# A change to a kernel

A Trainium2 kernel in Tile. Each change is traced through the code before it is run; then its result is given, and at the end why.

## The inputs

From the reference program:

~~~python
D_MODEL = 2048
BATCH = 1
SEQ = 256
DEPTH = 1
CHUNK = 64
HEAD_DIM = 128
D_MIX = D_MODEL
W_A = 6 * HEAD_DIM
W_B = 6 * HEAD_DIM
N_POOL_GROUPS = 4
POOL_WINDOWS = (2, 4, 8, 16)
G_C = HEAD_DIM
W_C = N_POOL_GROUPS * G_C
D_IN_TOT = 3 * W_A + 2 * W_B + W_C
K_SHORT = 3
K_CONFORMER = 31
K_FFN = 3
D_FF = 5632
RMS_EPS = 1e-6
LN_EPS = 1e-5
kernel_name = "hybrid_conv_pool_streaming_trunk"
_drawn_inputs = setup_inputs
def setup_inputs(seed: int = 0) -> dict:
    key = jax.random.key(seed)
    ks = jax.random.split(key, 20)
    f32 = jnp.float32
    nrm = lambda k, shape, scale: jax.random.normal(k, shape, f32) * scale
    gain = lambda k, shape: 1.0 + 0.05 * jax.random.normal(k, shape, f32)
    return {
        "x": jax.random.normal(ks[0], (BATCH, SEQ, D_MODEL), f32),
        "norm_mix_pre": gain(ks[1], (DEPTH, D_MODEL)),
        "norm_mix_post": gain(ks[2], (DEPTH, D_MODEL)),
        "norm_ffn_pre": gain(ks[3], (DEPTH, D_MODEL)),
        "norm_ffn_post": gain(ks[4], (DEPTH, D_MODEL)),
        "w_in": nrm(ks[5], (DEPTH, D_MODEL, D_IN_TOT), D_MODEL ** -0.5),
        "conv_a_w": nrm(ks[6], (DEPTH, K_SHORT, W_A), K_SHORT ** -0.5),
        "conv_b_w": nrm(ks[7], (DEPTH, K_CONFORMER, W_B), K_CONFORMER ** -0.5),
        "conv_b_bias": nrm(ks[8], (DEPTH, W_B), 0.01),
        "ln_b_gain": gain(ks[9], (DEPTH, W_B)),
        "ln_b_bias": nrm(ks[10], (DEPTH, W_B), 0.01),
        "pool_w": nrm(ks[11], (DEPTH, N_POOL_GROUPS, G_C, G_C), G_C ** -0.5),
        "pool_scale": 1.0 + 0.1 * jax.random.normal(ks[12], (DEPTH, W_C), f32),
        "w_out": nrm(ks[13], (DEPTH, D_MIX, D_MODEL), D_MIX ** -0.5),
        "w_up": nrm(ks[14], (DEPTH, D_MODEL, 2 * D_FF), D_MODEL ** -0.5),
        "conv_ffn_w": nrm(ks[15], (DEPTH, K_FFN, 2 * D_FF), K_FFN ** -0.5),
        "conv_ffn_bias": nrm(ks[16], (DEPTH, 2 * D_FF), 0.01),
        "w_down": nrm(ks[17], (DEPTH, D_FF, D_MODEL), D_FF ** -0.5),
    }
def setup_inputs(seed=0):
    import zlib
    import numpy as np
    out = dict(_drawn_inputs(seed))
    spreads = {}
    factors = {'conv_b_bias': 6.861, 'ln_b_gain': 2.693, 'ln_b_bias': 22.232, 'conv_ffn_bias': 6.916}
    for name, (base, spread) in spreads.items():
        noise = np.random.default_rng([zlib.crc32(name.encode()), seed]).standard_normal(out[name].shape)
        drawn = base * np.exp(spread * noise) if base else spread * noise
        out[name] = __import__('jax').numpy.asarray(drawn.astype(out[name].dtype))
    for name, factor in factors.items():
        out[name] = (out[name] * factor).astype(out[name].dtype)
    return out
~~~

## The kernel

This version passes the check below.

~~~python
from contextlib import ExitStack
import concourse.bass as bass
import concourse.tile as tile
from concourse import mybir
from concourse.masks import make_identity
from concourse._compat import with_exitstack
F32 = mybir.dt.float32
F32R = mybir.dt.float32r
BF16 = mybir.dt.bfloat16
AF = mybir.ActivationFunctionType
ALU = mybir.AluOpType
P = 128
T = 256
D = 2048
KD = D // P
N_HEADS = 6
N_POOL = 4
K_B = 31
KF = 44
RMS_EPS = 1e-6
LN_EPS = 1e-5
WINDOWS = (2, 4, 8, 16)
_FIELDS = [
    ("g_mix", KD), ("g_post", KD), ("g_ffn", KD), ("ca", 3 * N_HEADS), ("cb", K_B * N_HEADS),
    ("cbb", N_HEADS), ("lng", N_HEADS), ("lnb", N_HEADS), ("ps", N_POOL), ("cf", 3 * 2 * KF),
    ("cfb", 2 * KF),
]
_AT, _n = {}, 0
for _name, _w in _FIELDS:
    _AT[_name] = _n
    _n += _w
NV = _n
GROUP_IN, GROUP_OUT, GROUP_UP = 4, 8, 8
IN_PAIRS = (
    [("head", i, (18 + i, 24 + i)) for i in range(N_HEADS)]
    + [("pool", g, (30 + g, 31 + g)) for g in range(0, N_POOL, 2)]
    + [
        x
        for i in range(0, N_HEADS, 2)
        for x in (
            ("cv", i, (6 + i, 12 + i)),
            ("cv", i + 1, (7 + i, 13 + i)),
            ("b", i, (i, i + 1)),
        )
    ]
)
IN_ORDER = [m for _, _, pair in IN_PAIRS for m in pair]
OUT_ORDER = [12, 13, 14, 15] + list(range(0, 12))
UP_ORDER = [x for j in range(KF) for x in (j, KF + j)]
NATURAL = list(range(KF))
AHEAD = 4
POOL_TAPS = 8
PACE = {"head": 5, "pool": 4, "cv": 4, "b": 5}
@with_exitstack
def trunk_kernel(ctx: ExitStack, tc, xt, vec, g_row, pool_w, w_in, w_out, w_up, w_down, out):
    nc = tc.nc
    const = ctx.enter_context(tc.tile_pool(name="const", bufs=1))
    units = ctx.enter_context(tc.tile_pool(name="units", bufs=5))
    psum = ctx.enter_context(tc.tile_pool(name="psum", bufs=6, space=bass.MemoryType.PSUM))
    psmall = ctx.enter_context(tc.tile_pool(name="psmall", bufs=2, space=bass.MemoryType.PSUM))
    stat = ctx.enter_context(tc.tile_pool(name="stat", bufs=2))
    stream = (
        [w_in[i] for i in range(68)]
        + [w_out[i] for i in range(32)]
        + [w_up[i] for i in range(176)]
        + [w_down[i] for i in range(88)]
    )
    raws, parts = {}, {}
    pinned, loading = [False], [True]
    def pin(ins, where=pinned):
        if where[0]:
            tc.keep_in_program_order(ins)
    def cut(pieces):
        n = 1024 // pieces
        return [slice(c * n, (c + 1) * n) for c in range(pieces)]
    def load(i, pieces=1):
        raws[i] = units.tile([P, 1024], F32, tag="raw", bufs=4, name=f"raw{i}")
        for s in cut(pieces):
            pin(nc.sync.dma_start(raws[i][:, s], stream[i][:, s]), loading)
    def split_hi(i, pieces=1):
        if i not in raws:
            load(i)
        hi = units.tile([P, 1024], F32R, tag="whi", name=f"whi{i}")
        lo = units.tile([P, 1024], F32R, tag="wlo", name=f"wlo{i}")
        parts[i] = (hi, lo)
        for s in cut(pieces):
            pin(nc.scalar.activation(hi[:, s], raws[i][:, s], AF.Copy))
    def split_lo(i, pieces=1):
        raw = raws.pop(i)
        hi, lo = parts[i]
        for s in cut(pieces):
            pin(nc.vector.tensor_tensor(
                lo[:, s], raw[:, s], hi[:, s].bitcast(F32), ALU.subtract
            ))
    done = [0]
    def ahead(i, fn=None):
        todo = range(done[0], min(i + AHEAD + 1, len(stream)))
        done[0] = max(done[0], todo.stop)
        for j in todo:
            split_hi(j)
            if fn:
                fn()
                fn = None
            split_lo(j)
        if fn:
            fn()
    background, late = [], []
    clock, closed = [0], [False]
    def run_background(n):
        while n > 0 and background and not closed[0]:
            background.pop(0)()
            n -= 1
    def later(n, fn):
        late.append((clock[0] + n, fn))
    def tick():
        clock[0] += 1
        due = [e for e in late if e[0] <= clock[0]]
        for e in due:
            late.remove(e)
            e[1]()
    def finish_background():
        while background or late:
            run_background(len(background))
            if late:
                late.pop(0)[1]()
    xT = const.tile([P, KD, T], F32, name="xT")
    vec_sb = const.tile([P, NV], F32, name="vec_sb")
    n_first = 3 * KD
    def load_x(k, n):
        src = xt[k // 4][:, (k % 4) * T : (k % 4 + n) * T]
        pin(nc.sync.dma_start(xT[:, k : k + n].rearrange("p k t -> p (k t)"), src), loading)
    load_x(0, 1)
    nc.scalar.dma_start(vec_sb[:, :n_first], vec[:, :n_first])
    load(0, 2)
    load_x(1, 1)
    for c in range(1, 4):
        load_x(2 * c, 2)
        load(c)
    idle = const.tile([P, P], BF16, name="idle")
    nc.vector.memset(idle, 0.0)
    table = const.tile([P, 1], F32, name="table")
    nc.scalar.activation(table, idle[:, :1], AF.Copy)
    def keep_busy(n):
        warm = psum.tile([P, 512], F32, tag="mm", name="warm")
        for _ in range(n):
            tc.keep_in_program_order(
                nc.tensor.matmul(
                    warm, idle, idle[:, None, :].to_broadcast([P, 4, P]), start=True, stop=True
                )
            )
    keep_busy(10)
    def v(name, i):
        return vec_sb[:, _AT[name] + i : _AT[name] + i + 1]
    ones = const.tile([P, P], F32, name="ones")
    nc.gpsimd.memset(ones, 1.0)
    ident = const.tile([P, P], F32, name="ident")
    make_identity(nc, ident)
    mhalf = const.tile([P, 2], F32, name="mhalf")
    nc.gpsimd.memset(mhalf, -0.5)
    def rsqrt(ssq, n, count, eps, name):
        m = stat.tile([P, n], F32, tag=f"m{n}", name=f"m_{name}")
        pin(nc.vector.tensor_scalar(m, ssq, 1.0 / count, eps, ALU.mult, ALU.add))
        r = stat.tile([P, n], F32, tag=f"r{n}", name=f"r_{name}")
        nc.gpsimd.tensor_tensor(r, m, mhalf[:, :n], ALU.pow)
        return r
    def squares_by_token(parts_, name):
        ps = psmall.tile([P, 512], F32, tag="small", name=f"ss_{name}")
        cols = [(t, o) for t in parts_ for o in range(0, t.shape[-1], T)]
        for h in range(2):
            for n, (t, o) in enumerate(cols):
                nc.tensor.matmul(
                    ps[:, h : h + 1], t[:, o + h * P : o + (h + 1) * P], ones[:, :1],
                    start=(n == 0), stop=(n == len(cols) - 1),
                )
        return ps[:, :2]
    def token_rsqrt(parts_, count, eps, name):
        return rsqrt(squares_by_token(parts_, name), 2, count, eps, name)
    def over_partitions(r, name):
        ps = psmall.tile([P, 512], F32, tag="small", name=f"bc_{name}")
        for h in range(2):
            nc.tensor.matmul(
                ps[:, h * P : (h + 1) * P], r[:, h : h + 1].to_broadcast([P, P]), ident,
                start=True, stop=True,
            )
        return ps[:, :T]
    def product(ps, w_hi, w_lo, h, first, last):
        terms = ((w_hi, h[:, 0]), (w_hi, h[:, 1]), (w_lo, h[:, 0]))
        for n, (w, x) in enumerate(terms):
            nc.tensor.matmul(
                ps, w, x, start=first and n == 0, stop=last and n == 2, skip_group_check=True
            )
    def bank(name):
        return psum.tile([P, 2, T], F32, tag="mm", name=name)
    def mm_column(u0, ps, ht, opens, order=NATURAL):
        for h in range(2):
            ahead(u0 + h)
            whi, wlo = parts.pop(u0 + h)
            for kk in range(8):
                k = 8 * h + kk
                c = slice(kk * P, (kk + 1) * P)
                product(ps, whi[:, c], wlo[:, c], ht[:, order[k]], opens and k == 0, k == KD - 1)
            tick()
    def mm_pair(u0, name, ht, order=NATURAL, between=None):
        ps = bank(name)
        mm_column(u0, ps[:, 0], ht, True, order)
        if between:
            between()
        mm_column(u0 + 2, ps[:, 1], ht, False, order)
        return ps
    def mm_group(u0, name, ht, n, before, order=NATURAL):
        pss = [bank(f"{name}{m}") for m in range(n // 2)]
        rows = 8 // n
        for u in range(KD // rows):
            for kk in range(rows):
                before(rows * u + kk)
            ahead(u0 + u)
            whi, wlo = parts.pop(u0 + u)
            for kk in range(rows):
                k = rows * u + kk
                for m in range(n):
                    c = slice((kk * n + m) * P, (kk * n + m + 1) * P)
                    product(
                        pss[m // 2][:, m % 2], whi[:, c], wlo[:, c], ht[:, order[k]],
                        k == 0 and m % 2 == 0, k == KD - 1,
                    )
            tick()
        return pss
    def twice(t):
        return t[:, None, :].to_broadcast([P, 2, T])
    with tc.tile_pool(name="mix", bufs=1) as mix, tc.tile_pool(name="mixt", bufs=2) as mixt:
        h1 = const.tile([P, KD, 2, T], F32R, tag="ht", name="h1")
        sum_x = mix.tile([P, 512], F32, tag="sum", name="sum_x")
        def square_sum(src, total, first, name):
            sq = total
            if not first:
                sq = mixt.tile([P, 512], F32, tag="sq", name=name)
            pin(nc.scalar.activation(sq, src, AF.Square))
            if not first:
                nc.gpsimd.tensor_tensor(total, total, sq, ALU.add)
        def two(t, kg):
            return t[:, 2 * kg : 2 * kg + 2].rearrange("p k t -> p (k t)")
        def make_hi(k, ht, gain):
            pin(nc.scalar.activation(ht[:, k, 0], xT[:, k], AF.Copy, scale=v(gain, k)))
        def make_lo(k, ht, gain):
            pin(nc.vector.scalar_tensor_tensor(
                ht[:, k, 1], xT[:, k], v(gain, k), ht[:, k, 0].bitcast(F32),
                ALU.mult, ALU.subtract,
            ))
        def start(k):
            make_hi(k, h1, "g_mix")
            make_lo(k, h1, "g_mix")
            if k == 0:
                split_hi(0, 2)
                split_lo(0, 2)
                done[0] = 1
            kg = k // 2
            if k % 2:
                if 0 < kg < 5:
                    load_x(2 * kg + 6, 2)
                square_sum(two(xT, kg), sum_x, kg == 0, f"sqx{kg}")
        first = mm_group(0, "in", h1, GROUP_IN, start)
        edge = mix.tile([P, N_POOL, 16], F32, name="edge")
        for g, w in enumerate(WINDOWS):
            for t in range(w - 1):
                nc.gpsimd.memset(edge[:, g, t : t + 1], float(w) / (t + 1))
        pin(nc.sync.dma_start(vec_sb[:, n_first:], vec[:, n_first:]), loading)
        pw_sb = mix.tile([P, N_POOL, P], F32, name="pw_sb")
        pin(nc.sync.dma_start(pw_sb, pool_w.rearrange("g c d -> c g d")), loading)
        loading[0] = False
        y_t = mix.tile([P, KD, 2, T], F32R, name="y_t")
        yo = mix.tile([P, KD, T], F32, name="yo")
        glu6 = mix.tile([P, N_HEADS, T], F32, name="glu6")
        acc6 = mix.tile([P, N_HEADS, 2, T], F32, name="acc6")
        accp = mix.tile([P, 2, T], F32, name="accp")
        stats = {}
        def token_scales():
            bc = over_partitions(stats["rx"], "x")
            r_bc = mix.tile([P, T], F32, name="r_bc")
            nc.scalar.activation(r_bc, bc, AF.Copy)
            rr_bc = mix.tile([P, T], F32, name="rr_bc")
            nc.scalar.activation(rr_bc, bc, AF.Square)
            stats["r"], stats["rr"] = r_bc, rr_bc
        def keep(k, y):
            nc.scalar.activation(y_t[:, k, 0], y, AF.Copy)
            nc.vector.tensor_tensor(y_t[:, k, 1], y, y_t[:, k, 0].bitcast(F32), ALU.subtract)
        def tmp(name):
            return mixt.tile([P, T], F32, tag="t", bufs=7, name=name)
        heads = {}
        def head_glu(i, ps):
            vg = mixt.tile([P, 2, T], F32, tag="vg", name=f"vg{i}")
            nc.vector.tensor_tensor(vg, ps, twice(stats["r"]), ALU.mult)
            nc.scalar.activation(vg[:, 1], vg[:, 1], AF.Sigmoid)
            glu = glu6[:, i]
            nc.gpsimd.tensor_tensor(glu, vg[:, 0], vg[:, 1], ALU.mult)
            acc = [acc6[:, i, j] for j in range(2)]
            cb = lambda s: v("cb", (K_B - 1 - s) * N_HEADS + i)
            nc.scalar.activation(acc[0], glu, AF.Identity, scale=cb(0), bias=v("cbb", i))
            nc.scalar.activation(acc[1], glu, AF.Copy, scale=cb(1))
            def tap(s):
                a, o = acc[s % 2], s - s % 2
                nc.vector.scalar_tensor_tensor(
                    a[:, o:], glu[:, : T - o], cb(s), a[:, o:], ALU.mult, ALU.add
                )
            def close():
                nc.gpsimd.tensor_tensor(
                    acc[0][:, 1:], acc[0][:, 1:], acc[1][:, : T - 1], ALU.add
                )
            ap = accp[:, i % 2]
            base = K_B - POOL_TAPS
            def pool_tap(s):
                if s == base:
                    nc.scalar.activation(ap, glu, AF.Copy, scale=cb(s))
                    return
                o = s - base
                p = tmp(f"p{i}_{s}")
                nc.scalar.activation(p[:, : T - o], glu[:, : T - o], AF.Copy, scale=cb(s))
                nc.gpsimd.tensor_tensor(ap[:, o:], ap[:, o:], p[:, : T - o], ALU.add)
            def pool_close():
                nc.gpsimd.tensor_tensor(
                    acc[1][:, base - 1 :], acc[1][:, base - 1 :], ap[:, : T - base + 1], ALU.add
                )
            def both(s):
                tap(s)
                if s - 2 < POOL_TAPS:
                    pool_tap(base + s - 2)
                if s - 2 == POOL_TAPS:
                    pool_close()
            for s in range(2, base):
                background.append(lambda s=s: both(s))
            background.append(close)
            heads[i] = acc
        def layer_norm():
            acc = [heads[i][0] for i in range(N_HEADS)]
            sq = [heads[i][1] for i in range(N_HEADS)]
            tot = [mix.tile([P, T], F32, name=f"lnt{j}") for j in range(2)]
            def mean():
                for i in range(1, N_HEADS):
                    a = acc[0] if i == 1 else tot[0]
                    nc.gpsimd.tensor_tensor(tot[0], a, acc[i], ALU.add)
                closed[0] = True
                later(2, mean_product)
            def mean_product():
                ps = psmall.tile([P, 512], F32, tag="small", name="ln_mean")
                nc.tensor.matmul(ps[:, :T], ones, tot[0], start=True, stop=True)
                mu = mix.tile([P, T], F32, name="mu")
                nc.scalar.activation(mu, ps[:, :T], AF.Copy, scale=1.0 / (N_HEADS * P))
                stats["mu"] = mu
                closed[0] = False
            def centre(i):
                nc.vector.tensor_tensor(acc[i], acc[i], stats["mu"], ALU.subtract)
                nc.scalar.activation(sq[i], acc[i], AF.Square)
                if i:
                    a = sq[0] if i == 1 else tot[1]
                    nc.gpsimd.tensor_tensor(tot[1], a, sq[i], ALU.add)
            def variance():
                closed[0] = True
                later(2, variance_product)
            def variance_product():
                stats["rl"] = token_rsqrt([tot[1]], N_HEADS * P, LN_EPS, "ln")
                later(1, spread)
            def spread():
                stats["ln"] = over_partitions(stats["rl"], "ln")
                closed[0] = False
            def finish(i):
                nc.vector.tensor_tensor(acc[i], acc[i], stats["ln"], ALU.mult)
                nc.scalar.activation(
                    acc[i], acc[i], AF.Silu, scale=v("lng", i), bias=v("lnb", i)
                )
                keep(N_HEADS + i, acc[i])
            background.append(mean)
            for i in range(N_HEADS):
                background.append(lambda i=i: centre(i))
            background.append(variance)
            for i in range(N_HEADS):
                background.append(lambda i=i: finish(i))
        def pool_group(g, u):
            w = WINDOWS[g]
            pad = 16
            up = mixt.tile([P, pad + T], F32, tag="up", name=f"up{g}")
            nc.gpsimd.memset(up[:, :pad], 0.0)
            nc.vector.tensor_tensor(up[:, pad:], u, stats["r"], ALU.mult)
            s, step, at = up, 1, 0
            while step < w:
                n = mixt.tile([P, pad + T], F32, tag="t", bufs=7, name=f"win{g}_{step}")
                at += step
                nc.gpsimd.tensor_tensor(
                    n[:, at:], s[:, at:], s[:, at - step : pad + T - step], ALU.add
                )
                s, step = n, 2 * step
            def close():
                nc.vector.tensor_tensor(
                    s[:, pad : pad + w - 1], s[:, pad : pad + w - 1], edge[:, g, : w - 1],
                    ALU.mult,
                )
                pooled = tmp(f"pooled{g}")
                nc.vector.scalar_tensor_tensor(
                    pooled, s[:, pad:], 1.0 / w, up[:, pad:], ALU.mult, ALU.subtract
                )
                later(2, lambda: product(pooled))
            def product(pooled):
                ps = psmall.tile([P, 512], F32, tag="small", name=f"pool{g}")
                nc.tensor.matmul(ps[:, :T], pw_sb[:, g], pooled, start=True, stop=True)
                k = 2 * N_HEADS + g
                nc.scalar.activation(y_t[:, k, 0], ps[:, :T], AF.Copy, scale=v("ps", g))
                nc.vector.scalar_tensor_tensor(
                    y_t[:, k, 1], ps[:, :T], v("ps", g), y_t[:, k, 0].bitcast(F32),
                    ALU.mult, ALU.subtract,
                )
            later(2, close)
        def short_conv(i, ps):
            ca = lambda k: v("ca", k * N_HEADS + i)
            cv = tmp(f"cv{i}")
            nc.vector.tensor_tensor(cv, ps[:, 0], stats["rr"], ALU.mult)
            nc.vector.tensor_tensor(cv, ps[:, 1], cv, ALU.mult)
            a = tmp(f"sa{i}")
            nc.scalar.activation(a, cv, AF.Copy, scale=ca(2))
            for s in (1, 2):
                nc.vector.scalar_tensor_tensor(
                    a[:, s:], cv[:, : T - s], ca(2 - s), a[:, s:], ALU.mult, ALU.add
                )
            stats[f"a{i}"] = a
        def short_gate(i, ps):
            br = mixt.tile([P, 2, T], F32, tag="vg", name=f"br{i}")
            nc.vector.tensor_tensor(br, ps, twice(stats["r"]), ALU.mult)
            for j in range(2):
                nc.gpsimd.tensor_tensor(br[:, j], br[:, j], stats.pop(f"a{i + j}"), ALU.mult)
                keep(i + j, br[:, j])
        def evacuate(kind, i, ps):
            if kind == "head":
                head_glu(i, ps)
                if i == N_HEADS - 1:
                    layer_norm()
            elif kind == "pool":
                for j in range(2):
                    pool_group(i + j, ps[:, j])
            elif kind == "cv":
                short_conv(i, ps)
            else:
                short_gate(i, ps)
        u0 = 8
        waiting = [(kind, i, ps) for (kind, i, _), ps in zip(IN_PAIRS, first)]
        def scales_a():
            stats["rx"] = token_rsqrt([sum_x], D, RMS_EPS, "x")
        later(1, scales_a)
        later(2, token_scales)
        def between(kind):
            while waiting:
                evacuate(*waiting.pop(0))
            run_background(PACE[kind])
        for kind, i, _ in IN_PAIRS[GROUP_IN // 2 :]:
            ps = mm_pair(u0, f"in_{kind}{i}", h1, between=lambda: between(kind))
            u0 += 4
            waiting.append((kind, i, ps))
            between(kind)
        sum_y = mix.tile([P, 2, T], F32, tag="sum", name="sum_y")
        last_sq = mix.tile([P, T], F32, name="last_sq")
        def out_tiles(m, ps, n=2):
            sq = sum_y
            if m:
                sq = mixt.tile([P, 2, T], F32, tag="sq", name=f"sqy{m}")
            nc.scalar.activation(sq[:, :n], ps[:, :n], AF.Square)
            if m:
                nc.gpsimd.tensor_tensor(sum_y[:, :n], sum_y[:, :n], sq[:, :n], ALU.add)
            for j in range(n):
                nc.scalar.activation(
                    yo[:, m + j], ps[:, j], AF.Copy, scale=v("g_post", m + j)
                )
        def mixing(k):
            if k == 9:
                finish_background()
            else:
                run_background(4)
        pss = mm_group(u0, "o", y_t, GROUP_OUT, mixing, OUT_ORDER)
        u0 += 16
        for n, ps in enumerate(pss):
            out_tiles(2 * n, ps)
        def most_squares():
            m = stat.tile([P, 2], F32, tag="m2y", name="m_y15")
            nc.vector.tensor_scalar(
                m, squares_by_token([sum_y.rearrange("p j t -> p (j t)")], "y15"),
                1.0 / D, RMS_EPS, ALU.mult, ALU.add,
            )
            stats["m_y"] = m
        for m in range(GROUP_OUT, KD - 2, 2):
            out_tiles(m, mm_pair(u0, f"o{m}", y_t, OUT_ORDER))
            u0 += 4
        ps = bank("o14")
        mm_column(u0, ps[:, 0], y_t, True, OUT_ORDER)
        out_tiles(KD - 2, ps, 1)
        later(1, most_squares)
        last = bank("o15")
        mm_column(u0 + 2, last[:, 0], y_t, True, OUT_ORDER)
        u0 += 4
        pinned[0] = True
        pin(nc.scalar.activation(last_sq, last[:, 0], AF.Square))
        m_y = stat.tile([P, 2], F32, tag="m2", name="m_y")
        ps = squares_by_token([last_sq], "y")
        pin(nc.vector.scalar_tensor_tensor(
            m_y, ps, 1.0 / D, stats["m_y"], ALU.mult, ALU.add
        ))
        r = stat.tile([P, 2], F32, tag="r2", name="r_y")
        nc.gpsimd.tensor_tensor(r, m_y, mhalf, ALU.pow)
        keep_busy(5)
        r_y = over_partitions(r, "y")
        keep_busy(8)
        ahead(u0)
        pin(nc.scalar.activation(yo[:, KD - 1], last[:, 0], AF.Copy, scale=v("g_post", KD - 1)))
        h2 = const.tile([P, KD, 2, T], F32R, tag="ht", name="h2")
        sum_2 = const.tile([P, 512], F32, name="sum_2")
        def scale_y(kg, ks=None):
            ks = ks or slice(2 * kg, 2 * kg + 2)
            r = r_y[:, None, :].to_broadcast([P, ks.stop - ks.start, T])
            pin(nc.vector.tensor_tensor(yo[:, ks], yo[:, ks], r, ALU.mult))
        def add_x(kg, ks=None):
            ks = ks or slice(2 * kg, 2 * kg + 2)
            pin(nc.vector.tensor_tensor(xT[:, ks], xT[:, ks], yo[:, ks], ALU.add))
            for k in range(ks.start, ks.stop):
                make_hi(k, h2, "g_ffn")
        def parts_of(kg):
            for k in (2 * kg, 2 * kg + 1):
                make_lo(k, h2, "g_ffn")
        def weave(k):
            ahead(u0 + k, lambda: elementwise(k))
        def elementwise(k):
            kg, odd = divmod(k, 2)
            if k == 0:
                for j in range(2):
                    scale_y(0, slice(j, j + 1))
                    add_x(0, slice(j, j + 1))
                    make_lo(j, h2, "g_ffn")
            if not odd:
                if kg < 7:
                    scale_y(kg + 1)
                    add_x(kg + 1)
            else:
                if kg < 7:
                    parts_of(kg + 1)
                square_sum(two(xT, kg), sum_2, kg == 0, f"sq2{kg}")
        first = mm_group(u0, "up", h2, GROUP_UP, weave)
        u0 += 16
        pinned[0] = False
    with tc.tile_pool(name="ffn", bufs=1) as ffn, tc.tile_pool(name="ffnt", bufs=2) as ffnt:
        g_hi = ffn.tile([P, KF, T], F32R, name="g_hi")
        g_lo = ffn.tile([P, KF, T], F32R, name="g_lo")
        r2_bc = ffn.tile([P, T], F32, name="r2_bc")
        def scales():
            r_2 = token_rsqrt([sum_2], D, RMS_EPS, "x2")
            later(1, lambda: nc.scalar.activation(r2_bc, over_partitions(r_2, "x2"), AF.Copy))
        later(1, scales)
        blocks = {}
        def transpose_blocks(c):
            t = units.tile([P, 4, T], F32, tag="raw", bufs=4, name=f"blocks{c}")
            blocks[c] = t
            tc.keep_in_program_order(nc.vector.transpose(
                t.rearrange("p k t -> p (k t)"),
                xT[:, 4 * c : 4 * c + 4].rearrange("p k t -> p (k t)"),
            ))
        def move_blocks(c, a):
            for b in range(4):
                src = blocks[c].rearrange("p k (h t) -> p (k h) t", h=2)
                dst = xT[:, 4 * c : 4 * c + 4].rearrange("p k (h t) -> p (k h) t", h=2)
                nc.sync.dma_start(
                    dst[32 * b : 32 * b + 32, :, 32 * a : 32 * a + 32],
                    src[32 * a : 32 * a + 32, :, 32 * b : 32 * b + 32],
                )
        def conv3(u, m, name):
            cf = lambda k: v("cf", k * 2 * KF + m)
            a = ffnt.tile([P, T], F32, tag=name, name=f"{name}{m}")
            nc.scalar.activation(a, u, AF.Identity, scale=cf(2), bias=v("cfb", m))
            for s in (1, 2):
                nc.vector.scalar_tensor_tensor(
                    a[:, s:], u[:, : T - s], cf(2 - s), a[:, s:], ALU.mult, ALU.add
                )
            return a
        def gate(j, ps):
            u = ffnt.tile([P, 2, T], F32, tag="u", name=f"u{j}")
            nc.vector.tensor_tensor(u, ps, twice(r2_bc), ALU.mult)
            a = conv3(u[:, 0], j, "cg")
            nc.scalar.activation(a, a, AF.Silu)
            b = conv3(u[:, 1], KF + j, "cv")
            nc.gpsimd.tensor_tensor(a, a, b, ALU.mult)
            nc.scalar.activation(g_hi[:, j], a, AF.Copy)
            nc.vector.tensor_tensor(g_lo[:, j], a, g_hi[:, j].bitcast(F32), ALU.subtract)
        n_first = GROUP_UP // 2
        for j in range(n_first, KF):
            ps = mm_pair(
                u0, f"gv{j}", h2,
                between=(lambda: [gate(i, first[i]) for i in range(n_first)])
                if j == n_first else None,
            )
            u0 += 4
            gate(j, ps)
            if 4 <= j < 28:
                c, at = divmod(j - 4, 6)
                if at == 0:
                    transpose_blocks(c)
                elif at < 5:
                    move_blocks(c, at - 1)
        tail_sb = const.tile([P, 4, D], F32, tag="ht", name="tail_sb")
        yg = [tail_sb[:, h] for h in range(2)]
        g_post, junk = tail_sb[:, 2], tail_sb[:, 3]
        nc.scalar.dma_start(g_post, g_row.to_broadcast([P, D]))
        ssq = [stat.tile([P, 4], F32, name=f"ssq{h}", tag=f"ssq{h}") for h in range(2)]
        def mm_rows(u, kg, pss, halves=(0, 1)):
            ahead(u)
            whi, wlo = parts[u]
            for j in range(2):
                k = 2 * kg + j
                w1, w2 = whi[:, j * 512 : (j + 1) * 512], wlo[:, j * 512 : (j + 1) * 512]
                for h in halves:
                    s = slice(h * P, (h + 1) * P)
                    nc.tensor.matmul(pss[h], g_hi[:, k, s], w1, start=(k == 0), stop=False)
                    nc.tensor.matmul(pss[h], g_hi[:, k, s], w2, start=False, stop=False)
                    nc.tensor.matmul(pss[h], g_lo[:, k, s], w1, start=False, stop=(k == KF - 1))
        def square_block(nb, h, ps):
            c = slice(nb * 512, (nb + 1) * 512)
            nc.scalar.activation(
                junk[:, c], ps, AF.Square, accum_out=ssq[h][:, nb : nb + 1]
            )
        def gain_block(nb, h, ps):
            c = slice(nb * 512, (nb + 1) * 512)
            nc.vector.tensor_tensor(yg[h][:, c], ps, g_post[:, c], ALU.mult)
        n_kg = KF // 2
        tail = 4
        for nb in range(4):
            ps = [psum.tile([P, 512], F32, tag="mm", name=f"d{nb}{h}") for h in range(2)]
            for kg in range(n_kg - (tail if nb == 3 else 0)):
                mm_rows(u0 + nb * n_kg + kg, kg, ps)
            if nb < 3:
                for h in range(2):
                    square_block(nb, h, ps[h])
                    gain_block(nb, h, ps[h])
        mean3 = []
        for h in range(2):
            s = stat.tile([P, 1], F32, tag="s1", name=f"s{h}")
            nc.vector.tensor_reduce(s, ssq[h][:, :3], mybir.AxisListType.X, ALU.add)
            m = stat.tile([P, 1], F32, tag="m3", name=f"mean3{h}")
            nc.vector.tensor_scalar(m, s, 1.0 / D, RMS_EPS, ALU.mult, ALU.add)
            mean3.append(m)
        def x2(h, k, n):
            return xT[:, k : k + n, h * P : (h + 1) * P]
        def by_tile(t):
            return t.rearrange("p (k c) -> p k c", c=P)
        for h in range(2):
            for kg in range(n_kg - tail, n_kg):
                mm_rows(u0 + 3 * n_kg + kg, kg, ps, (h,))
            square_block(3, h, ps[h])
            m = stat.tile([P, 1], F32, tag="m1", name=f"m_f{h}")
            nc.vector.tensor_scalar(
                m, ssq[h][:, 3:4], 1.0 / D, mean3[h], ALU.mult, ALU.add
            )
            r = stat.tile([P, 1], F32, tag="r1", name=f"r_f{h}")
            nc.gpsimd.tensor_tensor(r, m, mhalf[:, :1], ALU.pow)
            gain_block(3, h, ps[h])
            for k, n in ((0, 4), (4, 4), (8, 4), (12, 4)):
                c = slice(k * P, (k + n) * P)
                y = by_tile(yg[h][:, c])
                if k == 8:
                    nc.scalar.activation(y, y, AF.Copy, scale=r)
                    nc.gpsimd.tensor_tensor(y, y, x2(h, k, n), ALU.add)
                else:
                    nc.vector.scalar_tensor_tensor(y, y, r, x2(h, k, n), ALU.mult, ALU.add)
                nc.sync.dma_start(out[h * P : (h + 1) * P, c], yg[h][:, c])
def _lay_out(np, i):
    f = np.ascontiguousarray
    x = i["x"].reshape(T, D)
    xt = f(x.reshape(T, 4, 4, P).transpose(1, 3, 2, 0).reshape(4, P, 4 * T))
    cols = lambda a, n: a.reshape(-1, n, P).transpose(2, 0, 1).reshape(P, -1)
    vec = f(np.concatenate([
        cols(i["norm_mix_pre"][0], KD), cols(i["norm_mix_post"][0], KD),
        cols(i["norm_ffn_pre"][0], KD), cols(i["conv_a_w"][0], N_HEADS),
        cols(i["conv_b_w"][0], N_HEADS), cols(i["conv_b_bias"][0], N_HEADS),
        cols(i["ln_b_gain"][0], N_HEADS), cols(i["ln_b_bias"][0], N_HEADS),
        cols(i["pool_scale"][0], N_POOL), cols(i["conv_ffn_w"][0], 2 * KF),
        cols(i["conv_ffn_bias"][0], 2 * KF),
    ], axis=1))
    def by_columns(w, order, group, rows=None):
        t = w.reshape(KD, P, -1, P)
        if rows is not None:
            t = t[rows]
        n = 8 // group
        head = t[:, :, order[:group]].reshape(KD // n, n, P, group, P).transpose(0, 2, 1, 3, 4)
        tail = t[:, :, order[group:]].reshape(2, 8, P, -1, P).transpose(3, 0, 2, 1, 4)
        return f(np.concatenate([head.reshape(-1, P, 1024), tail.reshape(-1, P, 1024)]))
    w_down = i["w_down"][0].reshape(KF // 2, 2, P, 4, 512).transpose(3, 0, 2, 1, 4)
    return {
        "xt": xt, "vec": vec, "g_row": f(i["norm_ffn_post"]), "pool_w": f(i["pool_w"][0]),
        "w_in": by_columns(i["w_in"][0], IN_ORDER, GROUP_IN),
        "w_out": by_columns(i["w_out"][0], NATURAL[:KD], GROUP_OUT, OUT_ORDER),
        "w_up": by_columns(i["w_up"][0], UP_ORDER, GROUP_UP),
        "w_down": f(w_down.reshape(88, P, 1024)),
    }
def kernel(**inputs):
    import numpy as np
    import concourse.bacc as bacc
    from concourse.bass_utils import run_bass_kernel_spmd as run
    laid = _lay_out(np, {k: np.asarray(a) for k, a in inputs.items()})
    nc = bacc.Bacc("TRN2", target_bir_lowering=False, num_devices=1)
    args, arrays = [], {}
    for name, a in laid.items():
        arrays[f"in_{name}"] = a
        args.append(nc.dram_tensor(f"in_{name}", a.shape, mybir.dt.from_np(a.dtype), kind="ExternalInput").ap())
    args.append(nc.dram_tensor("out_0", (T, D), F32, kind="ExternalOutput").ap())
    with tile.TileContext(nc, schedule_with_timeline_sim=True) as tc:
        trunk_kernel(tc, *args)
    r = run(nc, [arrays], core_ids=[0])
    return np.asarray(r.results[0]["out_0"]).reshape(1, T, D)
~~~

## The check

Each version is built for the chip and then run in the instruction-level simulator with its race detector on. The run must end, and the outputs must be finite and agree with the reference within bounds. A version can fail by a data race, a semaphore race, a deadlock, NaN or inf, wrong values, a read of memory that it has not written, or a refusal by the build. The simulator fills memory that was never written with NaN and refuses most reads of bytes that still belong to an earlier tile. Tile gives a tile its slot at its first write; tiles of one tag take their slots in the order in which the code first writes them, while other ready work may be reordered; a deadlock over slots is found when the kernel is built.

## Change 1, to the kernel above

~~~diff
--- before.py
+++ after.py
@@ -48,6 +48,7 @@
 OUT_ORDER = [12, 13, 14, 15] + list(range(0, 12))
 UP_ORDER = [x for j in range(KF) for x in (j, KF + j)]
 NATURAL = list(range(KF))
+PAD = 8
 AHEAD = 4
 POOL_TAPS = 8
 PACE = {"head": 5, "pool": 4, "cv": 4, "b": 5}
@@ -56,7 +57,7 @@
     nc = tc.nc
     const = ctx.enter_context(tc.tile_pool(name="const", bufs=1))
     units = ctx.enter_context(tc.tile_pool(name="units", bufs=5))
-    psum = ctx.enter_context(tc.tile_pool(name="psum", bufs=6, space=bass.MemoryType.PSUM))
+    psum = ctx.enter_context(tc.tile_pool(name="psum", bufs=3, space=bass.MemoryType.PSUM))
     psmall = ctx.enter_context(tc.tile_pool(name="psmall", bufs=2, space=bass.MemoryType.PSUM))
     stat = ctx.enter_context(tc.tile_pool(name="stat", bufs=2))
     stream = (
@@ -80,8 +81,8 @@
     def split_hi(i, pieces=1):
         if i not in raws:
             load(i)
-        hi = units.tile([P, 1024], F32R, tag="whi", name=f"whi{i}")
-        lo = units.tile([P, 1024], F32R, tag="wlo", name=f"wlo{i}")
+        hi = units.tile([P, 1024 + PAD], F32R, tag="whi", name=f"whi{i}")[:, :1024]
+        lo = units.tile([P, 1024 + PAD], F32R, tag="wlo", name=f"wlo{i}")[:, :1024]
         parts[i] = (hi, lo)
         for s in cut(pieces):
             pin(nc.scalar.activation(hi[:, s], raws[i][:, s], AF.Copy))
@@ -140,8 +141,10 @@
     nc.vector.memset(idle, 0.0)
     table = const.tile([P, 1], F32, name="table")
     nc.scalar.activation(table, idle[:, :1], AF.Copy)
+    def banks(name):
+        return psum.tile([P, 2, 512], F32, tag="mm", name=name)
     def keep_busy(n):
-        warm = psum.tile([P, 512], F32, tag="mm", name="warm")
+        warm = banks("warm")[:, 0]
         for _ in range(n):
             tc.keep_in_program_order(
                 nc.tensor.matmul(
@@ -183,32 +186,45 @@
                 start=True, stop=True,
             )
         return ps[:, :T]
-    def product(ps, w_hi, w_lo, h, first, last):
+    def product(ps, w_hi, w_lo, h, opens, last):
         terms = ((w_hi, h[:, 0]), (w_hi, h[:, 1]), (w_lo, h[:, 0]))
         for n, (w, x) in enumerate(terms):
             nc.tensor.matmul(
-                ps, w, x, start=first and n == 0, stop=last and n == 2, skip_group_check=True
+                ps, w, x, start=opens and n == 0, stop=last and n == 2, skip_group_check=True
             )
-    def bank(name):
-        return psum.tile([P, 2, T], F32, tag="mm", name=name)
-    def mm_column(u0, ps, ht, opens, order=NATURAL):
+    def wide_product(ps, w_hi, w_lo, h, opens, last):
+        def by_lo():
+            nc.tensor.matmul(ps[:, :T], w_lo, h[:, 0], start=False, stop=False)
+        if last:
+            by_lo()
+        nc.tensor.matmul(ps, w_hi, h, start=opens, stop=last)
+        if not last:
+            by_lo()
+    def mm_column(u0, ps, ht, order=NATURAL, wide=False):
         for h in range(2):
             ahead(u0 + h)
             whi, wlo = parts.pop(u0 + h)
             for kk in range(8):
                 k = 8 * h + kk
                 c = slice(kk * P, (kk + 1) * P)
-                product(ps, whi[:, c], wlo[:, c], ht[:, order[k]], opens and k == 0, k == KD - 1)
+                args = (whi[:, c], wlo[:, c], ht[:, order[k]], k == 0, k == KD - 1)
+                if wide:
+                    wide_product(ps, *args)
+                else:
+                    product(ps[:, :T], *args)
             tick()
-    def mm_pair(u0, name, ht, order=NATURAL, between=None):
-        ps = bank(name)
-        mm_column(u0, ps[:, 0], ht, True, order)
+    def mm_pair(u0, name, ht, order=NATURAL, between=None, wide=False):
+        ps = banks(name)
+        mm_column(u0, ps[:, 0], ht, order, wide)
         if between:
             between()
-        mm_column(u0 + 2, ps[:, 1], ht, False, order)
-        return ps
+        mm_column(u0 + 2, ps[:, 1], ht, order, wide)
+        return ps if wide else ps[:, :, :T]
     def mm_group(u0, name, ht, n, before, order=NATURAL):
-        pss = [bank(f"{name}{m}") for m in range(n // 2)]
+        pss = []
+        for m in range(n // 4):
+            ps = banks(f"{name}{m}")
+            pss += [ps[:, j].rearrange("p (j t) -> p j t", j=2) for j in range(2)]
         rows = 8 // n
         for u in range(KD // rows):
             for kk in range(rows):
@@ -225,10 +241,13 @@
                     )
             tick()
         return pss
+    def padded(pool, name, **kw):
+        t = pool.tile([P, KD, 2 * T + PAD], F32R, name=name, **kw)
+        return t[:, :, : 2 * T].rearrange("p k (j t) -> p k j t", j=2)
     def twice(t):
         return t[:, None, :].to_broadcast([P, 2, T])
     with tc.tile_pool(name="mix", bufs=1) as mix, tc.tile_pool(name="mixt", bufs=2) as mixt:
-        h1 = const.tile([P, KD, 2, T], F32R, tag="ht", name="h1")
+        h1 = padded(const, "h1", tag="ht")
         sum_x = mix.tile([P, 512], F32, tag="sum", name="sum_x")
         def square_sum(src, total, first, name):
             sq = total
@@ -267,7 +286,7 @@
         pw_sb = mix.tile([P, N_POOL, P], F32, name="pw_sb")
         pin(nc.sync.dma_start(pw_sb, pool_w.rearrange("g c d -> c g d")), loading)
         loading[0] = False
-        y_t = mix.tile([P, KD, 2, T], F32R, name="y_t")
+        y_t = padded(mix, "y_t")
         yo = mix.tile([P, KD, T], F32, name="yo")
         glu6 = mix.tile([P, N_HEADS, T], F32, name="glu6")
         acc6 = mix.tile([P, N_HEADS, 2, T], F32, name="acc6")
@@ -484,15 +503,15 @@
         for m in range(GROUP_OUT, KD - 2, 2):
             out_tiles(m, mm_pair(u0, f"o{m}", y_t, OUT_ORDER))
             u0 += 4
-        ps = bank("o14")
-        mm_column(u0, ps[:, 0], y_t, True, OUT_ORDER)
-        out_tiles(KD - 2, ps, 1)
+        ps = banks("o14")
+        mm_column(u0, ps[:, 0], y_t, OUT_ORDER)
+        out_tiles(KD - 2, ps[:, :1, :T], 1)
         later(1, most_squares)
-        last = bank("o15")
-        mm_column(u0 + 2, last[:, 0], y_t, True, OUT_ORDER)
+        last = ps[:, 1, :T]
+        mm_column(u0 + 2, ps[:, 1], y_t, OUT_ORDER)
         u0 += 4
         pinned[0] = True
-        pin(nc.scalar.activation(last_sq, last[:, 0], AF.Square))
+        pin(nc.scalar.activation(last_sq, last, AF.Square))
         m_y = stat.tile([P, 2], F32, tag="m2", name="m_y")
         ps = squares_by_token([last_sq], "y")
         pin(nc.vector.scalar_tensor_tensor(
@@ -504,9 +523,9 @@
         r_y = over_partitions(r, "y")
         keep_busy(8)
         ahead(u0)
-        pin(nc.scalar.activation(yo[:, KD - 1], last[:, 0], AF.Copy, scale=v("g_post", KD - 1)))
-        h2 = const.tile([P, KD, 2, T], F32R, tag="ht", name="h2")
-        sum_2 = const.tile([P, 512], F32, name="sum_2")
+        pin(nc.scalar.activation(yo[:, KD - 1], last, AF.Copy, scale=v("g_post", KD - 1)))
+        h2 = padded(const, "h2", tag="ht")
+        sum_2 = const.tile([P, T], F32, name="sum_2")
         def scale_y(kg, ks=None):
             ks = ks or slice(2 * kg, 2 * kg + 2)
             r = r_y[:, None, :].to_broadcast([P, ks.stop - ks.start, T])
@@ -535,7 +554,12 @@
             else:
                 if kg < 7:
                     parts_of(kg + 1)
-                square_sum(two(xT, kg), sum_2, kg == 0, f"sq2{kg}")
+                sq = mixt.tile([P, 2, T], F32, tag="sq", name=f"sq2{kg}")
+                pin(nc.scalar.activation(sq, xT[:, 2 * kg : 2 * kg + 2], AF.Square))
+                for j in range(2):
+                    a = (sq[:, 0], sum_2)[kg > 0]
+                    if kg or j:
+                        nc.gpsimd.tensor_tensor(sum_2, a, sq[:, j], ALU.add)
         first = mm_group(u0, "up", h2, GROUP_UP, weave)
         u0 += 16
         pinned[0] = False
@@ -546,6 +570,8 @@
         def scales():
             r_2 = token_rsqrt([sum_2], D, RMS_EPS, "x2")
             later(1, lambda: nc.scalar.activation(r2_bc, over_partitions(r_2, "x2"), AF.Copy))
+            for i, n in enumerate((1, 2, 4, 6)):
+                later(n, lambda i=i: gate(i, first[i]))
         later(1, scales)
         blocks = {}
         def transpose_blocks(c):
@@ -574,7 +600,12 @@
             return a
         def gate(j, ps):
             u = ffnt.tile([P, 2, T], F32, tag="u", name=f"u{j}")
-            nc.vector.tensor_tensor(u, ps, twice(r2_bc), ALU.mult)
+            if ps.shape[-1] == T:
+                nc.vector.tensor_tensor(u, ps, twice(r2_bc), ALU.mult)
+            else:
+                nc.scalar.activation(u, ps[:, :, T:], AF.Copy)
+                nc.vector.tensor_tensor(u, ps[:, :, :T], u, ALU.add)
+                nc.vector.tensor_tensor(u, u, twice(r2_bc), ALU.mult)
             a = conv3(u[:, 0], j, "cg")
             nc.scalar.activation(a, a, AF.Silu)
             b = conv3(u[:, 1], KF + j, "cv")
@@ -583,13 +614,14 @@
             nc.vector.tensor_tensor(g_lo[:, j], a, g_hi[:, j].bitcast(F32), ALU.subtract)
         n_first = GROUP_UP // 2
         for j in range(n_first, KF):
-            ps = mm_pair(
-                u0, f"gv{j}", h2,
-                between=(lambda: [gate(i, first[i]) for i in range(n_first)])
-                if j == n_first else None,
-            )
+            ps = mm_pair(u0, f"gv{j}", h2, wide=True)
             u0 += 4
-            gate(j, ps)
+            if j == n_first:
+                later(4, lambda ps=ps: gate(n_first, ps))
+            elif j == n_first + 1:
+                later(1, lambda ps=ps: gate(n_first + 1, ps))
+            else:
+                gate(j, ps)
             if 4 <= j < 28:
                 c, at = divmod(j - 4, 6)
                 if at == 0:
@@ -623,7 +655,8 @@
         n_kg = KF // 2
         tail = 4
         for nb in range(4):
-            ps = [psum.tile([P, 512], F32, tag="mm", name=f"d{nb}{h}") for h in range(2)]
+            pair = banks(f"d{nb}")
+            ps = [pair[:, h] for h in range(2)]
             for kg in range(n_kg - (tail if nb == 3 else 0)):
                 mm_rows(u0 + nb * n_kg + kg, kg, ps)
             if nb < 3:
~~~

### Trace

1. The hunks in diff order.
   - `PAD = 8`; pool `psum` goes from `bufs=6` to `bufs=3`.
   - `whi`/`wlo` grow to 1032 columns and are sliced back to 1024.
   - `banks` is `[P, 2, 512]` F32 in tag `mm`; `warm` is its first half.
   - `product` renames an argument; `wide_product` is new. `mm_column`, `mm_pair` and `mm_group` use two-bank tiles.
   - `padded` gives h1, h2 and y_t rows of 520 elements.
   - o14 and o15 share one tile; `sum_2` shrinks to `[P, T]` with new adds on gpsimd.
   - Gates of the first up tiles, and of j=4 and j=5, move into `later`; `gate` gets a branch for 512-wide input.
   - The down tiles become one pair per `nb`.

2. PSUM space. `[P, 2, 512]` F32 is 4096 bytes, two banks. Three slots take 6 banks and `psmall` takes 2, giving 8. The Trainium skill gives 8 banks of 2 KiB per partition, so the fit is exact.

3. SBUF space, rounding each tile up to 32 bytes.
   - const: 16384 + 2528 + 256 + 32 + 512 + 512 + 32 + 33280 (`ht`) + 1024 (`sum_2`) = 54560.
   - units: 4·4096 + 10·4128 = 57664. stat: ten tags × 2 × 32 = 640. Together 112864.
   - mix: 2048 + 256 + 2048 + 33280 + 16384 + 6144 + 12288 + 2048 + 1024 + 1024 + 2048 + 1024 + 1024 = 80640; mixt: 4096 + 7616 + 4096 + 2176 = 17984. Total 211488.
   - ffn: 45056·2 + 1024 = 91136; ffnt: 4096 + 2048 + 2048 = 8192. Total 212192.
   
   The Trainium skill puts usable space near 208 KiB, about 212,800 bytes, so about 600 remain. The growth is 320 bytes: 512 + 512 + 320 − 1024 in the mix phase. In the ffn phase y_t is gone, so growth is 512 + 320 − `sum_2`'s change. `sum_2` was 2048 and is now 1024, giving −192 there.

4. That mix figure is therefore +320 (211168 before), and the ffn figure falls from 212384 to 212192. The larger peak shrinks, so space closes below the peak that already fitted.

5. Does `tail_sb` still fit its tag? `[P, 4, 2048]` F32 is 32768 bytes against the slot of 33280 set by h1. It fits.

6. Padded operands. `t[:, :, : 2 * T].rearrange(...)` keeps `ht[:, k, 0]` and `ht[:, k, 1]` adjacent: 256 + 256 elements, pad after. `make_hi` and `make_lo` write exactly these; `keep` and the pool product write y_t the same way. Pad bytes have no reader. `hi[:, s]` and `whi[:, c]` stay within 1024.

7. Accumulation flags in the ordinary column. Formerly the second column shared a bank and passed `opens=False`. Now `ps[:, 0]` and `ps[:, 1]` lie in different banks, and `k == 0` opens each. A start clears only its own bank, so neither column harms the other. In `mm_group`, `ps[:, j].rearrange("p (j t) -> p j t", j=2)` is one bank holding two columns, and `k == 0 and m % 2 == 0` still opens once per bank. For m=1 the bits are clear, so the first write overwrites. n=4 gives 1 tile and 2 views; n=8 gives 2 tiles and 4 views, matching `m // 2`.

8. `wide_product` by hand. k=0: `matmul(ps, w_hi, h, start=True)` writes 512 columns, hi·hi in 0–255 and hi·lo in 256–511; then `by_lo` adds lo·hi to 0–255 with its bits set. k=7: both accumulate. k=15: `by_lo` first, then the full matmul with `stop=True`. Is anything added in the wrong half? The sum of halves is hi·hi + lo·hi + hi·lo, the same three terms as `product`. The output is 512 fp32, one bank. The `[P, 2, 256]` moving operand against a `[P, 512]` output has the form of `keep_busy`'s `[P, 4, P]`.

9. There is no `skip_group_check` here. Only one group is open in that bank; the narrower add lies inside the opened range, and the close is by the full-range matmul. `mm_rows` also runs one group per bank without the flag. How the check treats a narrower member is not printed; a small risk stays.

10. `gate` with 512 columns: ACT copies `ps[:, :, T:]` to `u`, DVE adds `ps[:, :, :T]` and `u`, then multiplies by `r2_bc`. Only one PSUM input per DVE instruction, which the Trainium skill requires. ACT and DVE touch the same banks, but the add depends on `u`, so a tracked edge orders them. `first` views end in 256 and take the old branch.

11. Is `r2_bc` written before `gate(0)`? Tick 1 runs `scales`, appending the `r2_bc` lambda due at tick 2, then gates due at 2, 3, 5, 7. At tick 2 `due` keeps list order: the lambda first, then gate 0. Gate 4 is queued after tick 4 with `later(4, ...)`, so tick 8; gate 5 after tick 8, so tick 9. `n_first` is 4 by then and is not reassigned later; `ps=ps` binds the tile.

12. Slot order in `mm`, three slots, the place where a deadlock would arise.
    - In the in phase, warm, the group tile, then pairs: a pair's tile is evacuated by `between` before the pair after next.
    - Out: two group tiles, then o8, o10, o12, o14. Each has its readers written before a third successor.
    - Then warm, warm with o14 still live: three slots exactly. up0 and up1 can take the two warm slots, which need only their matmuls.
    - gv4 can take slot three; if that is o14's, its last reader is the `yo[:, KD - 1]` copy, written earlier.
    - gv5 starts after tick 4; gates 0 and 1 (ticks 2, 3) have freed up0. gv6 starts after tick 8; gates 2 and 3 (ticks 5, 7) have freed up1. gv7 starts after tick 12; gate 4 ran at tick 8.
    
    Each needed release precedes the taker in program order, so no cycle forms.

13. o14/o15: `ps[:, :1, :T]` is read from bank 0 while column 15 fills bank 1, so no bank conflict. `last = ps[:, 1, :T]` is read after its column. `sq[:, :1]` matches one column.

14. `sum_2`: kg=0 skips j=0 and at j=1 writes sq0 + sq1; kg=1..7 adds both. The first access is a full write, so no stale read. `squares_by_token` sees width 256, so one term per half with start and stop. The gpsimd operands are all SBUF. Tag `sq` keeps 2048 bytes and two slots; each slot's release needs only the gpsimd adds.

15. Down phase: `pair[:, h]` is a whole bank, `k == 0` opens it, and the last pair's h=0 evacuation reads bank 0 while h=1 matmuls use bank 1. Three slots for four tiles, with readers of d0–d2 written before d3.

16. Weighing: no fault was found. The riskiest new access is gv5's and gv6's claim on the three slots, closed by `for i, n in enumerate((1, 2, 4, 6)):`, which places the freeing gates before those claims. The narrower accumulation of step 9 is the remaining doubt. The forecast is that the check is passed.

Verdict before the run: it passes the check (chance of passing: 86 in 100).

### Result

The version passed the check. It also gave the right result on a Trainium2 chip.

## Why change 1 passed

A near version read memory that it had not written, or went out of bounds:

~~~text
RuntimeError: Attempt to read data for sbuf tensor r2_bc_4410 (id: 503) accessed memory that's potentially conflicting with
  - win2_2_1402 (line 403, id: 179)
  - sa3_2150 (line 306, id: 268)
  - sa4_2436 (line 306, id: 298)
  - p5_29_2518 (line 306, 
~~~

From that version to this one:

~~~diff
--- before.py
+++ after.py
@@ -571,4 +571,6 @@
             r_2 = token_rsqrt([sum_2], D, RMS_EPS, "x2")
             later(1, lambda: nc.scalar.activation(r2_bc, over_partitions(r_2, "x2"), AF.Copy))
+            for i, n in enumerate((1, 2, 4, 6)):
+                later(n, lambda i=i: gate(i, first[i]))
         later(1, scales)
         blocks = {}
@@ -613,7 +615,4 @@
         n_first = GROUP_UP // 2
         for j in range(n_first, KF):
-            if j == n_first:
-                for i, n in enumerate((2, 3, 5, 7)):
-                    later(n, lambda i=i: gate(i, first[i]))
             ps = mm_pair(u0, f"gv{j}", h2, wide=True)
             u0 += 4
~~~

The delicate place is the order of two callbacks due at the same tick. `scales` runs at the first tick after the first up group, tick 1 in this count, and queues the `r2_bc` write for tick 2; `gate(0)`, which reads `twice(r2_bc)`, is also due at tick 2. `tick` builds `due` in list order, so whichever was appended first is traced first.

In this version the lines `for i, n in enumerate((1, 2, 4, 6)):` stand inside `scales`, after the `later(1, ...)` that writes `r2_bc`. The writer therefore precedes gate 0 in `late`, and Tile sees a write before the read.

The near version queued the gates before the first `mm_pair`, with `(2, 3, 5, 7)`. Those due ticks are the same, but the gates entered `late` before `scales` had appended the writer, so gate 0 was traced first and read `r2_bc` with no earlier write. The message fits: the bytes of `r2_bc` still belonged to `win2_2`, `sa3`, `sa4` and `p5_29`, tiles of tag `t` from the closed `mixt` pool. It does not print the reading instruction; gate 0's multiply is the likely one.

The deciding rule comes from the code (`due` keeps append order); the refusal comes from the message. The near version on a chip: not run.

The trace in hindsight. The forecast was right. Step 11 decided it: it ran `scales`, put the `r2_bc` lambda ahead of gate 0 in `due`, and noted that both fall at tick 2. Step 16 cites the line that queues the gates, but for slot release; the near version's run shows that the ordering closed in step 11 is what that line also protects.

Step 3 is false in "ten tags × 2 × 32 = 640". The `stat` tags are m2, r2, m2y, ssq0, ssq1, s1, m3, m1 and r1: nine, so 576. The mix total becomes 211424, the ffn total 212128, and about 700 bytes remain, not about 600. The sum 112864 in step 3 and the totals in step 4 (211168, 212384 and 212192) are too high by the same 64. The conclusion stands.

Step 9 left the check's treatment of the narrower matmul open; the pass settles that it is accepted here.

To carry over. When callbacks are queued by due tick and share a tick, check the append order as well as the tick: the callback that writes a tile must be appended before the one that reads it.
